# A change to a kernel

A Trainium2 kernel in Tile. Each change is traced through the code before it is run; then its result is given, and at the end why.

## The inputs

From the reference program:

~~~python
D_MODEL = 1024
BATCH = 1
SEQ = 256
DEPTH = 2
D_BRANCH = 512
M_HEADS = 4
M_HEAD_DIM = D_BRANCH // M_HEADS
M_CHUNK = 64
M_CONV = 4
R_BLOCKS = 8
R_BLOCK_DIM = D_BRANCH // R_BLOCKS
R_CONV = 4
R_C = 8.0
A_HEADS = 8
A_HEAD_DIM = D_BRANCH // A_HEADS
IDX_HEADS = 8
IDX_DIM = 64
TOPK_MAX = 256
Q_BLOCK = 128
ROPE_THETA = 10000.0
D_FF = 3 * D_MODEL
FFN_CONV = 3
EPS = 1e-6
IN_SPLITS = (
    2 * D_BRANCH,
    D_BRANCH,
    D_BRANCH,
    M_HEADS,
    M_HEADS,
    D_BRANCH,
    D_BRANCH,
    D_BRANCH,
    D_BRANCH,
    D_BRANCH,
    IDX_HEADS * IDX_DIM,
    IDX_DIM,
    IDX_HEADS,
    3 * D_MODEL,
)
N_IN = sum(IN_SPLITS)
DEPTH_2 = 1
D_MIX = 2 * D_MODEL
D_SSD = D_MIX // 2
D_SC = D_MIX - D_SSD
SSD_HEADDIM = 64
SSD_HEADS = D_SSD // SSD_HEADDIM
SSD_GROUPS = 4
SSD_HPG = SSD_HEADS // SSD_GROUPS
SSD_STATE = 128
SSD_CONV = 4
D_XBC = D_SSD + 2 * SSD_GROUPS * SSD_STATE
CHUNK = 128
SC_GROUPS = 16
SC_CONV = 3
N_META = 16
META_PAD = CHUNK - N_META
def setup_inputs(seed=0):
    out = dict(first_inputs(seed))
    for name, value in second_inputs(seed + 1).items():
        if name != "x":
            out[name + "_2"] = value
    return out
def setup_inputs(seed=0):
    import zlib
    import numpy as np
    out = dict(_drawn_inputs(seed))
    spreads = {}
    factors = {'mlstm_i_bias': 64.0,
     'rglru_b_a': 7.557,
     'rglru_b_x': 3.866,
     'ssd_norm_2': 10.044,
     'sc_norm_2': 11.072,
     'router_group_b_2': 24.818,
     'router_expert_b_2': 39.574,
     'norm_final_2': 8.067,
     'mlstm_conv_b': 2.917,
     'mlstm_norm': 2.784,
     'ssd_conv_b_2': 3.128,
     'norm_ffn_2': 7.451}
    for name, (base, spread) in spreads.items():
        noise = np.random.default_rng([zlib.crc32(name.encode()), seed]).standard_normal(out[name].shape)
        drawn = base * np.exp(spread * noise) if base else spread * noise
        out[name] = __import__('jax').numpy.asarray(drawn.astype(out[name].dtype))
    for name, factor in factors.items():
        out[name] = (out[name] * factor).astype(out[name].dtype)
    return out
~~~

## The kernel

This version passes the check below. Parts that the changes do not touch are left out, as marked.

~~~python
from contextlib import ExitStack
import concourse.bass as bass
import concourse.tile as tile
from concourse import mybir
from concourse._compat import with_exitstack
F32 = mybir.dt.float32
F32R = mybir.dt.float32r
I32 = mybir.dt.int32
BF16 = mybir.dt.bfloat16
AF = mybir.ActivationFunctionType
ALU = mybir.AluOpType
AX = mybir.AxisListType
# ... lines 13 to 19 left out
BIG = 1e30
# ... lines 21 to 27 left out
def tile_two_blocks(ctx: ExitStack, tc: tile.TileContext, I, out, dbg=None):
    nc = tc.nc
    V, S, G, PE = nc.vector, nc.scalar, nc.gpsimd, nc.tensor
# ... lines 31 to 74 left out
    with tc.tile_pool(name="ini", bufs=1) as ini:
# ... lines 76 to 97 left out
        V.tensor_scalar(ge, ji, 0.0, None, op0=ALU.is_ge)
        mask_t = c1p.tile([128, 256], F32, name="mask_t")
        V.tensor_scalar(mask_t, ge, 0.5, 2 * BIG, op0=ALU.subtract, op1=ALU.mult)
        vis = []
        for qt in range(2):
# ... lines 103 to 105 left out
            V.tensor_scalar(vq, le[:, :128 * (qt + 1)], 1.0, BIG, op0=ALU.subtract, op1=ALU.mult)
# ... lines 107 to 115 left out
    def split(hi, lo, src):
        S.activation(hi, src, AF.Copy)
        V.tensor_tensor(lo, src, hi.bitcast(F32), op=ALU.subtract)
    def split_rows(hl_, src, n):
        S.activation(hl_[0:n], src, AF.Copy)
        V.tensor_tensor(hl_[32:32 + n], src, hl_[0:n].bitcast(F32), op=ALU.subtract)
# ... lines 122 to 180 left out
        ps = bank()[:, :n1 - n0]
# ... lines 182 to 185 left out
        ps = [bank(), bank()]
# ... lines 187 to 235 left out
    def warm_root(f=AF.Ln):
        tc.keep_in_program_order(S.activation(warm, eps_c[:, 2:3], f))
# ... lines 238 to 242 left out
    def square_sum(ps, lo=NM, hi=TT2, g=None, fast=True):
        n = hi - lo
        sums = []
        def step(k):
            if k % 2 == 0:
                sums.append(sp.tile([128, 2, T], F32, name="sq", bufs=2)[:, :, :n])
            if g is not None:
                S.activation(sums[-1][:, k % 2], X[:, k, lo:hi], AF.Square, scale=g[:, k:k + 1])
# ... lines 251 to 260 left out
    def inv_root_cols(o, v, add=EPS / 4):
        q, z = (sp.tile([128, 2], F32, name=nm)[:, :v.shape[1]] for nm in ("cq", "cz"))
        S.activation(q, v, AF.Sqrt, bias=eps_c[:, 0:1])
        V.reciprocal(o, q)
        V.scalar_tensor_tensor(z, v, add, o, op0=ALU.add, op1=ALU.mult)
        V.tensor_tensor(z, z, q, op=ALU.add)
# ... lines 267 to 272 left out
    def inv_root(o, v, add=EPS / 4, bias=0):
        n = v.shape[1]
        q = sp.tile([128, T], F32, name="rq", bufs=1)[:v.shape[0], :n]
        S.activation(q, v, AF.Ln, bias=eps_c[:v.shape[0], bias:bias + 1])
        S.activation(q, q, AF.Exp, scale=-0.5)
        V.scalar_tensor_tensor(o, v, add, q, op0=ALU.add, op1=ALU.mult)
        V.tensor_tensor(o, o, q, op=ALU.mult)
        V.tensor_scalar(o, o, -0.25, 0.75, op0=ALU.mult, op1=ALU.add)
        V.tensor_tensor(o, o, q, op=ALU.mult)
# ... lines 282 to 292 left out
    class RawSplit:
        def __init__(self, g, before=0):
            self.g, self.lo = g, NM - before
            self.h, self.l = (raw8(F32R, T + before) for _ in range(2))
            if before:
                for dst, src in ((self.h, hh), (self.l, hl)):
                    S.activation(dst[:, :, :before], src[:, :, self.lo:NM].bitcast(F32), AF.Copy)
        def of(self, k, n0=NM, n1=TT2):
            return tuple(r[:, k, n0 - self.lo:n1 - self.lo] for r in (self.h, self.l))
        def __call__(self, p):
            with tc.high_priority(offset=URGENT):
                for k in (2 * p, 2 * p + 1):
                    h, l = self.of(k)
                    g = self.g[:, k:k + 1]
                    last = [S.activation(h, X[:, k, NM:], AF.Copy, scale=g),
                            V.scalar_tensor_tensor(l, X[:, k, NM:], g, h.bitcast(F32), op0=ALU.mult, op1=ALU.subtract)]
            return last
    def conv(o, ps, w, b, taps, n):
        if b is None:
            S.activation(o, ps, AF.Copy, scale=w(taps - 1))
        else:
            S.activation(o, ps, AF.Identity, bias=b, scale=w(taps - 1))
# ... lines 315 to 319 left out
        V.tensor_scalar(s, e, 2.0, None, op0=ALU.add)
        V.reciprocal(s, s)
        V.tensor_tensor(s, s, e, op=ALU.mult)
        V.tensor_tensor(s2, s, s, op=ALU.mult)
# ... lines 324 to 327 left out
        V.scalar_tensor_tensor(o, o, 2.0, s, op0=ALU.mult, op1=ALU.mult)
    def softplus(o, x, tmp):
        e, s, s2 = tmp
        V.tensor_scalar(e, x, -1.0, None, op0=ALU.mult)
        V.tensor_tensor(e, e, x, op=ALU.min)
        S.activation(e, e, AF.Exp)
        log1p_small(o, e, (s, s2))
        V.scalar_tensor_tensor(o, x, 0.0, o, op0=ALU.max, op1=ALU.add)
# ... lines 336 to 359 left out
    with ld_stack:
# ... lines 361 to 373 left out
        with tc.high_priority(offset=FIRST):
            def angles():
# ... lines 376 to 382 left out
                V.tensor_scalar(nrd, nrd, MAGIC, None, op0=ALU.subtract)
# ... lines 384 to 398 left out
            for q in range(2):
                for tt in range(2):
# ... lines 401 to 405 left out
                    copies.append(S.activation(xs, ps, AF.Copy) if tt else V.tensor_copy(xs, ps))
# ... lines 407 to 451 left out
    def block1(l):
# ... lines 453 to 455 left out
        def rope_into(dst, ps, c, s):
            n = ps.shape[1]
            sw = b1.tile([128, 2, T], F32, name="f2", bufs=6)[:, :n]
            for b in range(4):
                a = 32 * (b ^ 1)
                S.activation(sw[32 * b:32 * b + 32], ps[a:a + 32], AF.Copy)
# ... lines 462 to 487 left out
        ps = proj_few([(W, 5128, 64)], 64, NM, TT2, raw)
        rope_raw(kiT[:, None, :])(ps[:, None, :])
        ps = proj_few([(W, 5192, 8), (W, 2048, 8)], 16, NM, TT2, raw)
# ... lines 491 to 499 left out
        bias = []
        def index_chain():
            for qt in range(2):
                n = 128 * (qt + 1)
                acc = b1.tile([128, n], F32, name=f"acc{qt}")
                for hp in (0, 2):
                    for j in range(2):
# ... lines 507 to 512 left out
                        S.activation(rl, ps, AF.Relu, scale=0.125)
# ... lines 514 to 526 left out
                bq = b1.tile([128, n], F32, name=f"bias{qt}")
                V.tensor_scalar(bq, acc, -2e38, -BIG, op0=ALU.is_gt, op1=ALU.mult)
                V.tensor_tensor(bq, bq, vis[qt], op=ALU.add)
                bias.append(bq)
                dump(f"bias{l}{qt}", bq)
                yield
        def attention_chain():
            for qt, h0, nh in ((0, 0, 8), (1, 0, 4), (1, 4, 4)):
                while len(bias) <= qt:
# ... lines 536 to 539 left out
                for p in range(0, nh // 2, 2):
                    for j in range(2):
# ... lines 542 to 547 left out
                        V.scalar_tensor_tensor(sj[:, j, p:p + 2], ps, 0.125,
                                               bias[qt][:, None, :].to_broadcast([128, 2, n]),
# ... lines 550 to 554 left out
                for h in range(nh):
                    S.activation(s[:, h], s[:, h], AF.Exp, bias=nm[:, h:h + 1], accum_out=den[:, h:h + 1])
# ... lines 557 to 560 left out
                for h in range(hd, nh):
                    S.activation(s[:, h], s[:, h], AF.Copy, scale=den[:, h:h + 1])
                yield
                blocks = [(h, kt) for h in range(nh) for kt in range(qt + 1)]
                for q in range(2):
# ... lines 566 to 569 left out
                    S.activation(pt, ps, AF.Copy)
# ... lines 571 to 584 left out
        def gate_chain():
# ... lines 586 to 598 left out
            S.activation(lfi, ps, AF.Copy)
            V.tensor_tensor_scan(rows[:, 0], lfi[:, 0], zero[0:4].to_broadcast([4, T]), 0.0, op0=ALU.add, op1=ALU.add)
            V.tensor_tensor_scan(rows[:, 1], lfi[:, 0], lfi[:, 1], 0.0, op0=ALU.add, op1=ALU.max)
            V.tensor_tensor(rows[:, 2], lfi[:, 1], rows[:, 0], op=ALU.subtract)
            V.tensor_tensor(rows[:, 0], rows[:, 0], rows[:, 1], op=ALU.subtract)
# ... lines 604 to 612 left out
            S.activation(em, bm[:, :, 4:8], AF.Exp, scale=-1.0)
            yield
        def rglru_chain():
            for m in range(4):
# ... lines 617 to 621 left out
                S.activation(tr[:, 0], pg[:, 0], AF.Tanh, bias=rba[:, m:m + 1], scale=0.5)
                S.activation(tr[:, 1], pg[:, 1], AF.Tanh, bias=rbx[:, m:m + 1], scale=0.5)
                S.activation(ra[:, m], tr[:, 0], AF.Exp, bias=sc_n[:, m:m + 1], scale=sc_n[:, m:m + 1])
                S.activation(tr[:, 0], tr[:, 0], AF.Tanh, bias=sc_p[:, m:m + 1], scale=sc_p[:, m:m + 1])
# ... lines 626 to 638 left out
        def mlstm_chain():
# ... lines 640 to 642 left out
            for hp in range(2):
                Ps = []
                for j in range(2):
                    h = 2 * hp + j
                    ab = cbank()[:, :T]
                    PE.matmul(ab, lhsT=hot[:, h:h + 1].to_broadcast([64, 128]), rhs=rows2, start=True, stop=True)
                    e = b1.tile([128, 384], F32, name="f15", bufs=4)
                    V.scalar_tensor_tensor(e[:, 0:256], ab, bm[:, 0, h:h + 1], mask_t, op0=ALU.add, op1=ALU.min)
                    V.scalar_tensor_tensor(e[:, 256:384], ab[:, 128:256], bm[:, 1, h:h + 1], mask_t[:, :128],
                                           op0=ALU.add, op1=ALU.min)
                    S.activation(e, e, AF.Exp)
# ... lines 654 to 660 left out
                for tt in range(2):
# ... lines 662 to 669 left out
                    for j in range(2):
                        h = 2 * hp + j
                        S.activation(num[:, tt, h], pn[:, j, 0:128], AF.Copy, accum_out=mst[:, tt, 1, h:h + 1])
                    V.tensor_scalar(mst[:, tt, 1, hs], mst[:, tt, 1, hs], -1.0 / 128, None, op0=ALU.mult)
                    for j in range(2):
                        h = 2 * hp + j
                        sqm = b1.tile([128, 128], F32, name="sqm", bufs=2)
                        S.activation(sqm, num[:, tt, h], AF.Square, bias=mst[:, tt, 1, h:h + 1],
# ... lines 678 to 732 left out
        proj_tok(W, 4104, lambda tt, ps: S.activation(av[:, tt], ps, AF.Copy))
# ... lines 734 to 754 left out
        def mqk_done(c, ps):
            for j in range(2):
# ... lines 757 to 760 left out
                S.activation(th, y, AF.Tanh, scale=0.5)
# ... lines 762 to 766 left out
        proj_tok(W, 1024, lambda tt, ps: S.activation(
            vext[:, tt, :, 0:128], ps.rearrange("p (h v) -> p h v", h=4), AF.Copy))
        tick()
        og = f4([128, 4, T])
        def mo_done(c, ps):
            o = og[:, 2 * c:2 * c + 2]
            S.activation(o, ps, AF.Tanh, scale=0.5)
# ... lines 774 to 783 left out
        for n, i in enumerate((1, 2, 0)):
# ... lines 785 to 792 left out
            for mp in range(4):
                mg = mgs[mp // 2][:, 2 * (mp % 2):2 * (mp % 2) + 2]
                th = b1.tile([128, 2, T], F32, name="f2", bufs=6)
                proj(W, 5200 + 1024 * i + 256 * mp, lambda ps: S.activation(th, ps, AF.Tanh, scale=0.5))
# ... lines 797 to 810 left out
                if n == 2:
                    mh = b1.tile([128, 2, T], F32R, name="mh", bufs=2)
                    ml = b1.tile([128, 2, T], F32R, name="ml", bufs=2)
                    S.activation(mh, mg, AF.Copy, scale=0.5)
                    V.scalar_tensor_tensor(ml, mg, 0.5, mh.bitcast(F32), op0=ALU.mult, op1=ALU.subtract)
# ... lines 816 to 895 left out
        V.tensor_tensor(g_f1e, g_f1, g_f1, op=ALU.mult)
        V.tensor_scalar(g_f1e, g_f1e, EPS, None, op0=ALU.add)
# ... lines 898 to 902 left out
        V.tensor_scalar(g_f1e, g_f1e, 0.5, None, op0=ALU.mult)
        V.tensor_tensor(g12, P2["a"][0], P2["b"][0], op=ALU.mult)
        warm_root()
        ps = bank()[:, :NM]
# ... lines 907 to 911 left out
        scale_split(P2["a"][0], 0, NM)
        V.memset(rs[:, :NM], 1.0)
    prow2 = cp.tile([128, 2, 16], F32, name="prow2")
    Dcol = cp.tile([128, 8], F32, name="Dcol")
    g12 = cp.tile([128, 8], F32, name="g12")
    g_f1e = cp.tile([128, 8], F32, name="g_f1e")
    rbias = cp.tile([128, 20], F32, name="rbias")
    wr = cp.tile([128, KD, 20], F32, name="wr")
    before = cp.tile([128, 2, 128], BF16, name="before")
    down4 = cp.tile([128, 4], F32, name="down4")
    with c1:
        b1 = c1.enter_context(tc.tile_pool(name="b1", bufs=1, reuse_waits="tile"))
        fp = c1.enter_context(tc.tile_pool(name="fp", bufs=5, reuse_waits="tile"))
        def f5():
            return fp.tile([128, 4 * T], F32, name="f4")
        halves, fours = [], []
        def r4_():
            if not halves:
                w = raw8().rearrange("p k t -> p (k t)")
                halves.extend((w[:, :4 * T], w[:, 4 * TT2:4 * TT2 + 4 * T]))
            return halves.pop(0)
        def f4(shape):
            f = fours.pop(0)
            fours.append(f)
            return f().rearrange("p (a b c) -> p a b c", a=shape[1], b=shape[2]) if len(shape) == 4 else \
                f()[:, :shape[1] * shape[2]].rearrange("p (a b) -> p a b", a=shape[1])
        for l in range(2):
            block1(l)
            if "stop" in dbg and dbg["stop"] == l:
                return
    c2 = ExitStack()
    open_ring(ctx, "rb", 2, 0)
    bx = ctx.enter_context(tc.tile_pool(name="bx", bufs=1, reuse_waits="tile"))
    b2 = c2.enter_context(tc.tile_pool(name="b2", bufs=1, reuse_waits="tile"))
    W = I["w_in_2"][0]
    g_mix, scv, sbv, ssn, xcw, scn = P2["a"]
    g_f1, g_ffn = P2["b"]
    def roots():
        total()
        urgent(inv_root)(rs[:, NM:], st, EPS * EPS / 4, 1)
        tc.keep_in_program_order(S.activation(na, prow2[:, 1], AF.Exp))
    def residual():
        with tc.issue_after(z_ins[-1].ins):
            inv_root(s1, s1)
        for k in range(KD):
            V.scalar_tensor_tensor(X[:, k, NM:], X[:, k, NM:], g_f1[:, k:k + 1], s1, op0=ALU.mult, op1=ALU.mult)
        dump("xb1", X)
    warm_root()
    st = cbank()[:, :T]
    step, total = square_sum(st, g=g_f1e)
    na = b2.tile([128, 16], F32, name="na")
    s1 = b2.tile([128, T], F32, name="s1")
    Y = b2.tile([128, 16, T], F32, name="Y")
    dtp = b2.tile([128, 3, 16], F32, name="dtp")
    Ar = b2.tile([16, TT2], F32, name="Ar")
    Ak = b2.tile([128, 3, 16], F32, name="Ak")
    xdt = bx.tile([128, 3, D], F32, name="xdt")
    CB = b2.tile([128, 4, 416], F32, name="CB")
    tl = ((0, 128), (128, 256), (256, 272))
    def dt_chain(dts):
        ps = cbank()
        dt = b2.tile([128, 3, 16], F32, name="dt")
        V.memset(dt, 0.0)
        for i, (a, b) in enumerate(tl):
            PE.transpose(ps[:b - a, 16 * i:16 * i + 16], dts[:, a:b], ident[:16, :16])
        V.tensor_copy(dt[:, 0:2].rearrange("p a b -> p (a b)"), ps[:, 0:32])
        V.tensor_copy(dt[0:16, 2], ps[0:16, 32:48])
        V.tensor_tensor(dt, dt, prow2[:, 0:1].to_broadcast([128, 3, 16]), op=ALU.add)
        d3 = b2.tile([128, 3, 3, 16], F32, name="d3")
        softplus(dtp, dt, (d3[:, 0], d3[:, 1], d3[:, 2]))
        dA = b2.tile([128, 3, 16], F32, name="dA")
        V.scalar_tensor_tensor(dA, dtp, -1.0, na[:, None, :].to_broadcast([128, 3, 16]), op0=ALU.mult, op1=ALU.mult)
        yield
        yield
        ps = cbank()[0:16, :TT2]
        for i, (a, b) in enumerate(tl):
            PE.transpose(ps[:, a:b], dA[:b - a, i], ident[:b - a, :b - a])
        V.tensor_tensor_scan(Ar, ps, zero[0:16].to_broadcast([16, TT2]), 0.0, op0=ALU.add, op1=ALU.add)
        split_rows(rows2, Ar[:, NM:], 16)
        yield
# ... lines 992 to 999 stand in the diff
        for g in range(4):
            ps = cbank()
# ... lines 1002 to 1009 stand in the diff
        for q in range(2):
            for i, (a, b) in enumerate(tl):
                ps = cbank()[:b - a]
                for m in range(4):
                    PE.transpose(ps[:, 128 * m:128 * m + 128], xs2[:, 4 * q + m, a:b], ident)
                V.tensor_tensor(xdt[:b - a, i, 512 * q:512 * q + 512].rearrange("p (h d) -> p h d", d=64),
                                ps.rearrange("p (h d) -> p h d", d=64),
                                dtp[:b - a, i, 8 * q:8 * q + 8][:, :, None].to_broadcast([b - a, 8, 64]), op=ALU.mult)
            yield
    def ssd_decay(m):
        es = []
        for h in (2 * m, 2 * m + 1):
# ... lines 1022 to 1037 stand in the diff
        es = ssd_decay(0)
        yield
        for m in range(8):
            nxt = ssd_decay(m + 1) if m < 7 else None
            po = cbank()[:, :T]
            for i, (a, b) in enumerate(tl):
                c0, q0 = (0, 256, 400)[i], (0, 112, 240)[i]
                for j in range(2):
                    h = 2 * m + j
                    PE.matmul(po[64 * j:64 * j + 64, q0:T], lhsT=xdt[:b - a, i, 64 * h:64 * h + 64],
                              rhs=es[j][:b - a, c0:c0 + T - q0], start=i == 0, stop=i == 2, skip_group_check=True)
            V.scalar_tensor_tensor(Y[:, m], xs2[:, m, NM:], Dcol[:, m:m + 1], po, op0=ALU.mult, op1=ALU.add)
            es = nxt
            yield
    def xbc_done(m, ps):
        y = b2.tile([128, TT2], F32, name="cy", bufs=3)
        conv(y, ps, lambda tap: scv[:, 16 * tap + m:16 * tap + m + 1], sbv[:, m:m + 1], 4, TT2)
        th = b2.tile([128, TT2], F32, name="cth", bufs=2)
        S.activation(th, y, AF.Tanh, scale=0.5)
        dst = xs2[:, m] if m < 8 else (B2[:, m - 8] if m < 12 else C2_[:, m - 12])
        V.scalar_tensor_tensor(dst, th, 1.0, y, op0=ALU.add, op1=ALU.mult)
    def xbc(c):
        proj(W, 1024 + 256 * c, lambda m, ps: xbc_done(2 * c + m, ps), 0, TT2, plain if c == 4 else None)
    held = []
    def sc_units(c):
        x = normed if c else raws["mix"].of
        gcs = [b2.tile([128, 258], F32, name="gc", bufs=3) for _ in range(2)]
        def c_done(m, ps):
            if c == 0:
                held.append(ps)
            elif c == 1:
                V.tensor_tensor(gcs[m], ps, rs[:, 14:], op=ALU.mult)
            else:
                S.activation(gcs[m], ps, AF.Copy)
        proj(W, 4112 + 256 * c, c_done, 14, TT2, (step, scaling(g12, 4, ahead=300), None, None)[c],
             raws["mix"].of if c < 2 else normed, cbank if c == 1 else bank)
        yield
        def h_done(m, ps):
            if c == 0 and len(held) < 4:
                held.append(ps)
                return
            gc = gcs[m]
            mm_ = 2 * c + m
            if c == 0:
                V.tensor_tensor(gc, held[m], rs[:, 14:], op=ALU.mult)
                V.tensor_tensor(gc, gc, rs[:, 14:], op=ALU.mult)
            V.tensor_tensor(gc, gc, ps, op=ALU.mult)
            y = Y[:, 8 + mm_]
            S.activation(y, gc[:, 2:258], AF.Copy, scale=xcw[:, 16 + mm_:17 + mm_])
            for j in (1, 2):
                V.scalar_tensor_tensor(y, gc[:, 2 - j:258 - j], xcw[:, 8 * (2 - j) + mm_:8 * (2 - j) + mm_ + 1], y,
                                       op0=ALU.mult, op1=ALU.add)
        proj(W, 5136 + 256 * c, h_done, 14, TT2, at_step(ROOT_AT, roots) if c == 0 else None, x)
        yield
        def b_done(ps):
            o = Y[:, 8 + 2 * c:10 + 2 * c]
            if c == 0:
                for m in range(2):
                    h_done(m, held[2 + m])
                V.tensor_tensor(o, o, rs[:, None, NM:].to_broadcast([128, 2, T]), op=ALU.mult)
            V.tensor_tensor(o, o, ps, op=ALU.mult)
        if c == 0:
            proj(W, 3088, b_done, per_k=scaling(g12, 0, ahead=300), x=x, bank=cbank)
        else:
            proj(W, 3088 + 256 * c, b_done)
        yield
    sc0, sc1 = sc_units(0), sc_units(1)
    for u in (sc0, sc0, sc0, sc1):
        next(u)
    BC, xs2 = raw8(), raw8()
    B2, C2_ = BC[:, 0:4], BC[:, 4:8]
    zw = b2.tile([128, 2, 64], F32, name="zw")
    tc.keep_in_program_order(V.memset(zw, 0.0))
    V.memset(zw[:, 0, 32:33], 1.0 / 256)
    V.memset(zw[0:64, 1, 32:33], 1.0 / 64)
    V.memset(zw[64:128, 1, 33:34], 1.0 / 64)
    m_a = b2.tile([128, 416], F32, name="m_a")
    ji2 = b2.tile([128, 416], I32, name="ji2")
# ... lines 1116 to 1123 stand in the diff
    step, total = square_sum(ps, fast=False)
    for k in range(KD):
        step(k)
    total()
    S.activation(s1, ps, AF.Copy)
    xbc(6)
    ps = proj_few([(W, 3072, 16)], 16, 0, TT2)
    dts = b2.tile([16, TT2], F32, name="dts")
    S.activation(dts, ps[0:16], AF.Copy)
    xbc(7)
    dtc = dt_chain(dts)
    chains.append(dtc)
    chains.append(cb_chain())
    for c in range(4):
        tick()
        xbc(c)
    xdc = xdt_chain()
    chains.append(xdc)
    for n, _ in enumerate(u for c in (1, 2, 3) for u in (sc1 if c == 1 else sc_units(c))):
        tick()
        if n == 1:
            finish(xdc)
            finish(dtc)
            ssc = ssd_chain()
            chains.append(ssc)
    hot64 = b2.tile([64, 1024], F32R, name="hot64")
    V.tensor_copy(hot64.rearrange("p (r c) -> p r c", c=64),
                  hot[:, 0:16].bitcast(F32)[:, :, None].to_broadcast([64, 16, 64]))
    epsg = b2.tile([32, 2], F32, name="epsg")
    V.memset(epsg[:, 0:1], EPS)
    V.memset(epsg[:, 1:2], 16 * EPS)
    def group_stat(ms, rg, ssd):
        st = bank()[0:32, :T]
        for i, m in enumerate(ms):
            sq = sp.tile([128, 2, T], F32, name="sq", bufs=2)[:, 0]
            S.activation(sq, Y[:, m], AF.Square)
            c = m // 2 if ssd else 2 * (m - 8)
            PE.matmul(st, lhsT=zw[:, 1 - ssd, 32 - c:64 - c], rhs=sq, start=i == 0, stop=i == len(ms) - 1)
        r = sp.tile([32, T], F32, name="rq", bufs=1)
        S.activation(r, st, AF.Sqrt, bias=epsg[:, ssd:ssd + 1])
        V.reciprocal(r, r)
        split_rows(rg, r, 32)
    def norm_out(p, n, rg):
        yh = b2.tile([128, 2, T], F32R, name="mh", bufs=2)
        yl = b2.tile([128, 2, T], F32R, name="ml", bufs=2)
        for j in range(2):
            m = 2 * p + j
            rb = bank()[:, :T]
            if m < 8:
                PE.matmul(rb, lhsT=hot[:, m // 2:m // 2 + 1].to_broadcast([64, 128]), rhs=rg, start=True, stop=True)
            else:
                PE.matmul(rb, lhsT=hot64[:, 128 * (m - 8):128 * (m - 8) + 128], rhs=rg, start=True, stop=True)
            g = ssn[:, m:m + 1] if m < 8 else scn[:, m - 8:m - 7]
            V.scalar_tensor_tensor(Y[:, m], Y[:, m], g, rb, op0=ALU.mult, op1=ALU.mult)
        split(yh, yl, Y[:, 2 * p:2 * p + 2])
        defer(down_step, acc, cols(I["w_out_2"][0], 0, D, 256 * p, 2), n == 0, n == 7, yh, yl, router_sums)
    router = {}
    def tokens(q):
        res = []
        for tt in range(2):
            ps = bank()
            for i in range(4):
                PE.transpose(ps[:, 128 * i:128 * i + 128], X[:, 4 * q + i, NM + 128 * tt:NM + 128 * tt + 128], ident)
            res.append(ps)
        return res
    def token_split(q, banks, uh, ul, keep=None):
        cs = slice(512 * q, 512 * q + 512)
        for tt, ps in enumerate(banks):
            split(uh[:, tt, cs], ul[:, tt, cs], ps)
            if keep is not None:
                S.activation(keep[:, tt, cs], ps, AF.Copy)
    def token_tiles():
        return tuple(raw8(F32R, T).rearrange("p (a k) t -> p a (k t)", a=2) for _ in range(2))
    def router_sums(p):
        if not router:
            ps = bank()
            router["pt"], router["st"] = ps[0:20, :T], ps[:, T:T + 2]
            router["u"] = token_tiles()
            t = bx.tile([128, 3, D], F32, name="xdt")
            router["x"], router["a"] = t[:, 0:2], [t[:, 2, 512 * i:512 * i + 512] for i in range(2)]
# ... lines 1204 to 1222 left out
    def z_done(c, ps):
        o = b2.tile([128, 2, T], F32, name="zs", bufs=2)
        z_ins.append(S.activation(o, ps, AF.Tanh, scale=0.5))
        V.scalar_tensor_tensor(o, o, 1.0, ps, op0=ALU.add, op1=ALU.mult)
        y = Y[:, 2 * c:2 * c + 2]
        V.tensor_tensor(y, y, o, op=ALU.mult)
# ... lines 1229 to 1269 left out
    S.activation(logits, router["pt"], AF.Copy)
# ... lines 1271 to 1294 left out
    ps = cbank()
# ... lines 1296 to 1304 left out
    V.tensor_scalar(far, rank, 128.0, 4096.0, op0=ALU.is_ge, op1=ALU.mult)
    V.tensor_tensor(column_of[:, 0], r1[:, 6], far, op=ALU.add)
    V.tensor_scalar(far, rank, 128.0, 4096.0, op0=ALU.is_lt, op1=ALU.mult)
    V.scalar_tensor_tensor(column_of[:, 1], r1[:, 6], -128.0, far, op0=ALU.add, op1=ALU.add)
    first.close()
    def router_rest():
        ps = bank()
# ... lines 1312 to 1315 left out
        V.tensor_tensor(r4[:, 0], gl, b4(r1[:, 0]), op=ALU.subtract)
        S.activation(r4[:, 0], r4[:, 0], AF.Exp)
# ... lines 1318 to 1332 left out
        V.tensor_tensor(r1[:, 4], r1[:, 3], r1[:, 2], op=ALU.subtract)
        S.activation(r1[:, 4], r1[:, 4], AF.Exp)
# ... lines 1335 to 1350 left out
    def groups_in(p):
# ... lines 1352 to 1363 left out
        for k in range(KD):
# ... lines 1365 to 1369 left out
            S.activation(xh[:, k], ps, AF.Copy, scale=g_ffn[:, k:k + 1])
            V.scalar_tensor_tensor(xl[:, k], ps, g_ffn[:, k:k + 1], xh[:, k].bitcast(F32), op0=ALU.mult, op1=ALU.subtract)
        return xh, xl, sel
    def group_weights(g, sel):
# ... lines 1374 to 1381 left out
        S.activation(selt, pt[:, :T], AF.Copy)
# ... lines 1383 to 1409 left out
    after = []
    last_sel = []
    def moe_pass(p):
# ... lines 1413 to 1417 left out
        for g in range(4):
# ... lines 1419 to 1422 left out
            for j in range(4):
# ... lines 1424 to 1448 left out
                S.activation(a, pg, AF.Silu, scale=cs[:, 4:5])
# ... lines 1450 to 1476 left out
    def last_norm():
        warm_root(AF.Sqrt)
        y = [b3.tile([128, D], F32, name=nm) for nm in ("yh", "yl")]
        for q in range(2):
            cs = slice(512 * q, 512 * q + 512)
            for tt in range(2):
                sq = next_a()
                S.activation(sq, xtok[:, tt, cs], AF.Square, scale=0.5 / 32, accum_out=fs[:, tt, q:q + 1])
# ... lines 1485 to 1487 left out
        for tt in range(2):
            for q in range(2):
                cs = slice(512 * q, 512 * q + 512)
                if q:
                    S.activation(y[tt][:, cs], y[tt][:, cs], AF.Copy, scale=rf[:, tt:tt + 1])
# ... lines 1493 to 1533 left out
~~~

## The check

Each version is built for the chip and then run in the instruction-level simulator with its race detector on. The run must end, and the outputs must be finite and agree with the reference within bounds. A version can fail by a data race, a semaphore race, a deadlock, NaN or inf, wrong values, a read of memory that it has not written, or a refusal by the build. The simulator fills memory that was never written with NaN and refuses most reads of bytes that still belong to an earlier tile. Tile gives a tile its slot at its first write; tiles of one tag take their slots in the order in which the code first writes them, while other ready work may be reordered; a deadlock over slots is found when the kernel is built.

## Change 1, to the kernel above

~~~diff
--- before.py
+++ after.py
@@ -992,8 +992,8 @@
         ps = cbank()
         for i, (a, b) in enumerate(tl):
             PE.transpose(ps[:b - a, 16 * i:16 * i + 16], Ar[:, a:b], ident[:16, :16])
-        V.tensor_copy(Ak[:, 0:2].rearrange("p a b -> p (a b)"), ps[:, 0:32])
-        V.tensor_copy(Ak[0:16, 2], ps[0:16, 32:48])
+        V.tensor_scalar(Ak[:, 0:2].rearrange("p a b -> p (a b)"), ps[:, 0:32], -1.0, None, op0=ALU.mult)
+        V.tensor_scalar(Ak[0:16, 2], ps[0:16, 32:48], -1.0, None, op0=ALU.mult)
         yield
     def cb_chain():
         yield
@@ -1002,8 +1002,8 @@
             PE.matmul(ps[:, 0:256], lhsT=B2[:, g, 0:128], rhs=C2_[:, g, 16:272], start=True, stop=True)
             PE.matmul(ps[:, 256:400], lhsT=B2[:, g, 128:256], rhs=C2_[:, g, 128:272], start=True, stop=True)
             PE.matmul(ps[0:16, 400:416], lhsT=B2[:, g, 256:272], rhs=C2_[:, g, 256:272], start=True, stop=True)
-            S.activation(CB[:, g, 0:400], ps[:, 0:400], AF.Copy, scale=0.25)
-            S.activation(CB[0:16, g, 400:416], ps[0:16, 400:416], AF.Copy, scale=0.25)
+            V.tensor_tensor(CB[:, g, 0:400], ps[:, 0:400], m_a[:, 0:400], op=ALU.mult)
+            V.tensor_tensor(CB[0:16, g, 400:416], ps[0:16, 400:416], m_a[0:16, 400:416], op=ALU.mult)
             if g % 2:
                 yield
     def xdt_chain():
@@ -1022,16 +1022,12 @@
             ab = cbank()[:, :T]
             PE.matmul(ab, lhsT=hot[:, h:h + 1].to_broadcast([64, 128]), rhs=rows2, start=True, stop=True)
             e = b2.tile([128, 416], F32, name="se", bufs=4)
-            V.scalar_tensor_tensor(e[:, 0:256], ab, Ak[:, 0, h:h + 1], m_a[:, 0:256],
-                                   op0=ALU.subtract, op1=ALU.min)
-            V.scalar_tensor_tensor(e[:, 256:400], ab[:, 112:256], Ak[:, 1, h:h + 1], m_a[:, 256:400],
-                                   op0=ALU.subtract, op1=ALU.min)
-            V.scalar_tensor_tensor(e[0:16, 400:416], ab[0:16, 240:256], Ak[0:16, 2, h:h + 1],
-                                   m_a[0:16, 400:416], op0=ALU.subtract, op1=ALU.min)
-            S.activation(e[:, 0:400], e[:, 0:400], AF.Exp)
-            S.activation(e[0:16, 400:416], e[0:16, 400:416], AF.Exp)
-            V.tensor_tensor(e[:, 0:400], e[:, 0:400], CB[:, h // 4, 0:400], op=ALU.mult)
-            V.tensor_tensor(e[0:16, 400:416], e[0:16, 400:416], CB[0:16, h // 4, 400:416], op=ALU.mult)
+            S.activation(e[:, 0:256], ab, AF.Exp, bias=Ak[:, 0, h:h + 1])
+            S.activation(e[:, 256:400], ab[:, 112:256], AF.Exp, bias=Ak[:, 1, h:h + 1])
+            S.activation(e[0:16, 400:416], ab[0:16, 240:256], AF.Exp, bias=Ak[0:16, 2, h:h + 1])
+            V.scalar_tensor_tensor(e[:, 0:400], e[:, 0:400], BIG, CB[:, h // 4, 0:400], op0=ALU.min, op1=ALU.mult)
+            V.scalar_tensor_tensor(e[0:16, 400:416], e[0:16, 400:416], BIG, CB[0:16, h // 4, 400:416],
+                                   op0=ALU.min, op1=ALU.mult)
             es.append(e)
         return es
     def ssd_chain():
@@ -1116,8 +1112,7 @@
     G.iota(ji2[:, 0:256], pattern=[[1, 256]], base=NM, channel_multiplier=-1)
     G.iota(ji2[:, 256:400], pattern=[[1, 144]], base=0, channel_multiplier=-1)
     G.iota(ji2[:, 400:416], pattern=[[1, 16]], base=0, channel_multiplier=-1)
-    tc.keep_in_program_order(V.tensor_scalar(m_a, ji2, 0.0, None, op0=ALU.is_ge))
-    V.tensor_scalar(m_a, m_a, 0.5, 2 * BIG, op0=ALU.subtract, op1=ALU.mult)
+    tc.keep_in_program_order(V.tensor_scalar(m_a, ji2, 0.0, 0.25, op0=ALU.is_ge, op1=ALU.mult))
     for c in (4, 5):
         xbc(c)
     ps = cbank()[:, :T]
~~~

### Trace

1. The hunks in order.
 - `dt_chain`: the two copies from `ps` (a `cbank()` bank) into `Ak` become multiplies by -1.0. `Ak` is [128, 3, 16] in `b2`.
 - `cb_chain`: two ScalarE copies with scale 0.25 become two VectorE products of `ps` with `m_a`, written to `CB[:, g, 0:400]` and `CB[0:16, g, 400:416]`.
 - `ssd_decay`: three VectorE subtract/min operations, two Exp and two products become three Exp straight from `ab` (PSUM) with bias from `Ak`, and two VectorE min/mult. Tag `se`, bufs=4, is unchanged.
 - Setup: `m_a` becomes 0.25 or 0 from `ji2`. The second `tensor_scalar` on it goes.

2. Sign of `Ak`. The bank `ps` holds the transposed `Ar`. The new line gives `Ak = -Ar`. The old consumer computed `ab - Ak`. The new one computes `func(scale * in + bias)` with scale 1, which is `ab + Ak_new = ab - Ar`. The printed uses of `Ak` are the allocation, these two writes and the three biases, so no printed reader still expects the old sign. `Ak[16:128, 2]` stays unwritten, but the third bias reads only `Ak[0:16, 2, h:h + 1]`.

3. Operand legality. Each `tensor_scalar` in `dt_chain` has one PSUM input. Each product in `cb_chain` has one PSUM input and `m_a` in SBUF; the Trainium skill's page on PSUM allows VectorE at most one tensor input from PSUM, so this holds. ScalarE may read `ab` from PSUM, and a [P, 1] bias is an ordinary pointer operand. `e`, `Ak` and `ab` all start at partition 0. The min/mult instructions read two SBUF inputs, `e` and `CB`, both from partition 0, so the different-quadrant hang is not entered.

4. Who writes `m_a` before the first read? The three `iota` lines fill `ji2[:, 0:256]`, `[256:400]` and `[400:416]`. The one remaining `tensor_scalar` then writes all 416 columns of `m_a`. In code order this stands before `for c in (4, 5)`, while `chains.append(cb_chain())` comes after `xbc(7)`. The generator body starts later still, so Tile sees a write before each read. `(ji2 >= 0) * 0.25` gives 0.25 or 0, and no printed line needs the old ±1e30 values.

5. Mask geometry. In columns 0..255, `ji2 = 16 + t - p`. These are target times 16..271 against sources 0..127, so t=0 with p=16 gives 0 and is visible, while p=17 gives -1 and is masked. Columns 256..399 start at target 128 against source 128, which matches `ab[:, 112:256]` because 16+112=128. Columns 400..415 start at 256 against source 256, matching `ab[0:16, 240:256]`. The `CB` matmuls use the same ranges: `C2_[:, g, 16:272]`, `128:272` and `256:272`. Each masked entry becomes a zero in `CB`, and each visible one keeps the factor 0.25.

6. Coverage of `e`. For h=0 the three Exp write [128, 0:256], [128, 256:400] and [0:16, 400:416], of widths 256, 144 and 16. The first min/mult reads 0:400 and the second reads rows 0:16 of 400:416, all written. The matmuls in `ssd_chain` read 0:256 and 256:400 on 128 partitions, and 400:416 on `b - a = 16`. For m=3 and m=7 only h moves, to 6, 7 and 14, 15, and `h // 4` reaches at most 3. No unwritten byte is read.

7. Slots and order. `ssd_decay(0)` makes two `se` tiles. Each trip makes two more before the older pair is consumed, so four are live against bufs=4, as before. The number of `cbank()` calls is unchanged. `ab` was read by three VectorE instructions and is now read by three ScalarE ones. `CB` banks are drained by VectorE instead of ScalarE. All are Tile tiles whose dependencies are recorded at each access, and none of the new instructions waits on a later tile. `rows2` comes from `split_rows`, and `finish(dtc)` precedes `ssd_chain()`. No cycle arises from the hunks.

8. Can the unmasked Exp overflow? `dA` is minus `dtp` times `na`, with `dtp` from `softplus` and `na` from Exp, so `Ar` falls along time. For a visible pair, `ab - Ar` is at most about 0 and Exp is at most about 1. For a masked pair it is positive. The longest reach is target 16 against source 127, 111 steps, or target 128 against source 255, 127 steps. Exp exceeds fp32 above about 88, which needs an average step near 0.7 to 0.8. The draw of `dt` and `A` is inside `_drawn_inputs`, which is left out, so an infinity in `e` is possible but not shown.

9. What follows an infinity? The next instruction takes `op0=ALU.min` with `BIG` (1e30), so inf becomes 1e30. Then `op1=ALU.mult` with `CB`, which is exactly 0 there, gives 0. The min precedes the mult, so inf times 0 never forms. The scores in `CB` are finite and `m_a` is 0, so 0 is certain. No NaN reaches `PE.matmul(po...)`. Whether an infinity that lives only between these two instructions is itself refused cannot be settled from the printed code: the check says outputs must be finite, but also lists inf among the failures. This stays the open risk.

10. Values for visible pairs. Old: `exp(ab - Ak) * (0.25 * S)`. New: `exp(ab - Ar) * (S * 0.25)`, with min against 1e30 having no effect. The affine of ScalarE is one fused operation, so the subtraction is no less precise. Multiplying by 0.25 or -1 is exact. On the diagonal, rounding leaves an exponent near 0. The numbers agree.

11. Weighing. Mask geometry, sign, coverage, operand rules and slots all close. The riskiest new access is `S.activation(e[:, 0:256], ab, AF.Exp, bias=...)`, which runs over future pairs. Its overflow is neutralised by `BIG, CB[:, h // 4, 0:400], op0=ALU.min, op1=ALU.mult`. The forecast is a pass, with the main alternative an infinity reported on the way in `e`.

Verdict before the run: it passes the check (chance of passing: 56 in 100).

### Result

The version produced NaN or inf.

~~~text
NonfiniteError: dt.float32@big_13054_set+112:[[512, 128], [1, 144]]_acted has 1554 nonfinite elements, 8.430989583333332%
~~~

## Why change 1 failed

Another version passed the same check. Against the failing version:

~~~diff
--- before.py
+++ after.py
@@ -992,8 +992,8 @@
         ps = cbank()
         for i, (a, b) in enumerate(tl):
             PE.transpose(ps[:b - a, 16 * i:16 * i + 16], Ar[:, a:b], ident[:16, :16])
-        V.tensor_scalar(Ak[:, 0:2].rearrange("p a b -> p (a b)"), ps[:, 0:32], -1.0, None, op0=ALU.mult)
-        V.tensor_scalar(Ak[0:16, 2], ps[0:16, 32:48], -1.0, None, op0=ALU.mult)
+        V.tensor_copy(Ak[:, 0:2].rearrange("p a b -> p (a b)"), ps[:, 0:32])
+        V.tensor_copy(Ak[0:16, 2], ps[0:16, 32:48])
         yield
     def cb_chain():
         yield
@@ -1022,12 +1022,13 @@
             ab = cbank()[:, :T]
             PE.matmul(ab, lhsT=hot[:, h:h + 1].to_broadcast([64, 128]), rhs=rows2, start=True, stop=True)
             e = b2.tile([128, 416], F32, name="se", bufs=4)
-            S.activation(e[:, 0:256], ab, AF.Exp, bias=Ak[:, 0, h:h + 1])
-            S.activation(e[:, 256:400], ab[:, 112:256], AF.Exp, bias=Ak[:, 1, h:h + 1])
-            S.activation(e[0:16, 400:416], ab[0:16, 240:256], AF.Exp, bias=Ak[0:16, 2, h:h + 1])
-            V.scalar_tensor_tensor(e[:, 0:400], e[:, 0:400], BIG, CB[:, h // 4, 0:400], op0=ALU.min, op1=ALU.mult)
-            V.scalar_tensor_tensor(e[0:16, 400:416], e[0:16, 400:416], BIG, CB[0:16, h // 4, 400:416],
-                                   op0=ALU.min, op1=ALU.mult)
+            S.activation(e[:, 0:256], ab, AF.Relu, bias=Ak[:, 0, h:h + 1], scale=-1.0)
+            S.activation(e[:, 256:400], ab[:, 112:256], AF.Relu, bias=Ak[:, 1, h:h + 1], scale=-1.0)
+            S.activation(e[0:16, 400:416], ab[0:16, 240:256], AF.Relu, bias=Ak[0:16, 2, h:h + 1], scale=-1.0)
+            S.activation(e[:, 0:400], e[:, 0:400], AF.Exp, scale=-1.0)
+            S.activation(e[0:16, 400:416], e[0:16, 400:416], AF.Exp, scale=-1.0)
+            V.tensor_tensor(e[:, 0:400], e[:, 0:400], CB[:, h // 4, 0:400], op=ALU.mult)
+            V.tensor_tensor(e[0:16, 400:416], e[0:16, 400:416], CB[0:16, h // 4, 400:416], op=ALU.mult)
             es.append(e)
         return es
     def ssd_chain():
~~~

The message names a nonfinite activation result of shape [128, 144] over a row step of 512, with `+112`. That is `S.activation(e[:, 256:400], ab[:, 112:256], AF.Exp, bias=Ak[:, 1, h:h + 1])`: the suffix `_acted` most likely marks the function's result, and 1554 / (128·144) = 8.43 %.

The change took the minimum with `m_a` from in front of Exp and put `BIG` behind it. For masked pairs (target before source) the argument `ab - Ar` is positive, because `Ar` accumulates negative `dA`. In that block it spans up to 127 steps; above about 88.7 Exp exceeds fp32 and becomes inf. The simulator refuses that result before the following `op0=ALU.min` can clamp it. Rule: an activation's result must be finite when it is produced; it comes from the message.

The repair restores the sign of `Ak` (first hunk) and computes relu(`Ak - ab`), then Exp with scale -1 (second hunk), so the argument never exceeds 0. That is a cure: no inf arises.

On a chip, inf would be clamped to 1e30 and multiplied by a `CB` entry of exactly 0, so by the code's arithmetic only the checker objects; not run.

The trace in hindsight. Steps 9 and 11 are where the forecast went wrong. Step 9 showed that inf dies in `op0=ALU.min, op1=ALU.mult`, then left whether a transient infinity is refused as something that "cannot be settled from the printed code", and step 11 still forecast a pass. The check's own list names NaN or inf as a failure of its own, beside wrong values, which pointed to a refusal; the presence of `BIG` after Exp is itself a sign that inf was expected in `e`. Step 11's "neutralised" holds for the value but not for the check.

Step 8 found the right mechanism but stopped at "possible but not shown". It already had the 127 steps, the softplus and the Exp; the printed lines gave one more sign, that the old code took masked pairs down to -1e30 before Exp. An average step near 0.7 is enough to overflow; the size of that product depends on values not printed, and the run shows that it was reached.

Steps 2 to 7 and 10 hold for sign, geometry, coverage and slots.

To carry over. When a change moves a mask or clamp from before Exp to after it, bound the argument over the masked pairs too, since this check refuses an infinite activation result even if the next instruction removes it.
